# A change to a kernel

A Trainium2 kernel in Tile. Each change is traced through the code before it is run; then its result is given, and at the end why.

## The inputs

From the reference program:

~~~python
D_MODEL = 2048
BATCH = 1
SEQ = 256
DEPTH = 1
HEAD_DIM = 128
BRANCH_WIDTH = D_MODEL // 2
N_BRANCH = 3
PLE_DIM = 256
NORM_EPS = 1e-6
LRU_BLOCK = 64
LRU_BLOCKS = BRANCH_WIDTH // LRU_BLOCK
CONV_WIDTH = 4
LRU_C = 8.0
NSA_HEADS = BRANCH_WIDTH // HEAD_DIM
NSA_KV_HEADS = 2
NSA_GROUP = NSA_HEADS // NSA_KV_HEADS
NSA_KV_WIDTH = NSA_KV_HEADS * HEAD_DIM
CMP_BLOCK = 32
CMP_STRIDE = 16
CMP_HIDDEN = 256
SEL_BLOCK = 64
SEL_TOPK = 16
WINDOW = 512
NSA_Q_BLOCK = 32
FOX_HEADS = BRANCH_WIDTH // HEAD_DIM
FOX_Q_BLOCK = 128
FORGET_BIAS = 3.0
N_IN = sum(size for _, size in IN_SPLITS)
kernel_name = 'hybrid_rglru_nsa_fox_block'
~~~

The reference program's inputs, by name, type and shape:

~~~text
x: float32 [1, 256, 2048]
p: float32 [1, 1, 256, 256]
ln_gain: float32 [1, 2048]
w_in: float32 [1, 2048, 15904]
b_in: float32 [1, 15904]
conv_w: float32 [1, 4, 1024]
conv_b: float32 [1, 1024]
lru_wa: float32 [1, 16, 64, 64]
lru_ba: float32 [1, 1024]
lru_wx: float32 [1, 16, 64, 64]
lru_bx: float32 [1, 1024]
lru_lambda: float32 [1, 1024]
cmp_w1: float32 [1, 2, 4096, 256]
cmp_w2: float32 [1, 2, 256, 128]
cmp_pos: float32 [1, 2, 32, 128]
nsa_q_gain: float32 [1, 128]
nsa_k_gain: float32 [1, 128]
fox_q_gain: float32 [1, 128]
fox_k_gain: float32 [1, 128]
w_branch: float32 [1, 3, 1024, 2048]
w_out: float32 [1, 2048, 2048]
w_ple: float32 [1, 256, 2048]
ple_gain: float32 [1, 2048]
w_ple_gate: float32 [1, 2048, 2048]
~~~

## The kernel

This version passes the check below. Parts that the changes do not touch are left out, as marked.

~~~python
from collections import deque
from contextlib import ExitStack
import numpy as np
import concourse.bass as bass
import concourse.tile as tile
from concourse import mybir
from concourse._compat import with_exitstack
F32 = mybir.dt.float32
R32 = mybir.dt.float32r
AF = mybir.ActivationFunctionType
OP = mybir.AluOpType
AX = mybir.AxisListType
P = 128
D = 2048
S = 256
# ... lines 16 to 25 left out
KT = D // P
# ... lines 27 to 36 left out
for _name, _n in (("ln_gain", 16), ("conv_w", 32), ("conv_b", 8), ("ba", 8), ("bx", 8), ("lam", 8),
                  ("nq", 1), ("nk", 1), ("fq", 1), ("fk", 1), ("pos", 64), ("lru_x", 8), ("cmp", 4),
                  ("lru_gate", 8), ("nsa_gate", 8), ("fox_gate", 8), ("merge", 48), ("ple", 16)):
# ... lines 40 to 48 left out
NSA = [f"nsa{g}{p}{t}" for g in range(2) for p in range(2) for t in range(2)]
ROWS = [
    ("kk", 0, [("k_slc", 0, 256), ("k_win", 0, 256)]),
# ... lines 52 to 55 left out
] + [(nm, c, [(nm, 512 * c, 512)]) for c in range(2) for nm in ("fox_q", "fox_k", "fox_v")]
def segments(cols):
    return [(OFF[nm] + a, n) for nm, a, n in cols]
def plan():
    def item(kind, key, ks, n, src, rows=2, needs=(), starts=(), **more):
        return [dict(kind=kind, key=key, k=i, nk=rows, n=n, src=src, first=i == 0, last=i + rows == ks,
# ... lines 62 to 70 stand in the diff
            yield item("rows", c, KT, sum(m for _, _, m in parts), ("w_in", None, segments(parts)), what=what,
                       boff=sum(m for _, _, ps in ROWS[:r] for _, _, m in ps))
    out = cols("cmp", 0, parts=[("k_cmp", 0, 256), ("v_cmp", 0, 256)]) + cols("lru_x", 0) + cols("lru_x", 1)
# ... lines 74 to 85 stand in the diff
        out += r
    for c in range(12):
        b, j = divmod(c, 4)
# ... lines 89 to 96 stand in the diff
        out += item("gate", (c0, n), KT, n, ("w_ple_gate", None, [(c0, n)]), rows=1024 // n,
                    needs=lambda k: (f"ht{k // 4}",))
    at = 0
    for h in out:
        h["off"] = at
        at += h["nk"] * P * h["n"]
    return out, at
class Clock:
    def __init__(self):
        self.t = {"pe": 0.0, "v": 0.0, "a": 0.0, "g": 0.0, "d": 0.0}
        self.uses = {}
        self.tables = None
    def add(self, which, cost, out, ins, late=0.0):
        start = self.t[which]
        regions = [(out, True)] + [(x, False) for x in ins]
        spans = []
        for ap, writes in regions:
            free = list(ap.ap)[1:]
            lo = ap.offset
            hi = lo + sum(s * (n - 1) for s, n in free)
            name = ap.tensor.name
            spans.append((name, lo, hi, writes))
            for l, h, t, w, e in self.uses.get(name, ()):
                if (writes or w) and l <= hi and lo <= h:
                    start = max(start, t + (0.0 if e == which else 60.0))
        if which == "pe" and start > self.t["pe"] + 100: PRED.append((round(self.t["pe"]), round(start - self.t["pe"]), out.tensor.name))
        end = start + cost
        self.t[which] = end
        low = min(self.t[x] for x in ("pe", "v", "a"))
        for name, lo, hi, writes in spans:
            kept = [u for u in self.uses.get(name, ()) if u[2] > low and not (u[0] >= lo and u[1] <= hi and writes)]
            self.uses[name] = kept + [(lo, hi, end + late, writes, which)]
# ... lines 129 to 132 left out
class Metered:
    def __init__(self, eng, clock, which):
        self.eng, self.clock, self.which = eng, clock, which
    def __getattr__(self, name):
        call, clock, which = getattr(self.eng, name), self.clock, self.which
        def run(out, *args, **kw):
# ... lines 139 to 143 left out
            if name == "dma_start":
                clock.add("d", n * out.shape[0] * 4 / 331.0, out, [], 2000.0)
                return r
            if which == "pe":
                moving = args[1] if name == "matmul" else out
                parts = 1 if moving.dtype == R32 else 2
                cost = parts * max(50.0, n * (1 if name == "transpose" else parts) / 2.4 + 2.5)
            elif which == "a":
                func = args[1]
                tables = {AF.Sigmoid: 1, AF.Sqrt: 2, AF.Exp: 3}.get(func, clock.tables)
                if func == AF.Tanh and clock.tables == 2:
                    tables = 3
                cost = 140.0 + 0.833 * n + (1300.0 if tables != clock.tables else 0.0)
                clock.tables = tables
# ... lines 158 to 160 left out
                cost = 1000.0
            clock.add(which, cost, out, ins)
# ... lines 163 to 169 stand in the diff
        self.most = most
        self.clock = clock
# ... lines 172 to 177 stand in the diff
        self.urgent.append((name, gen))
    def tick(self, hurry=False):
        while len(self.active) < self.most and self.pending:
            self.active.append(self.pending.popleft())
        for group in (self.urgent, self.active):
            for task in list(group):
                if self.clock.behind() > self.slack and not hurry:
                    return
                try:
                    if next(task[1]) and group is self.active:
                        group.remove(task)
                        group.append(task)
                except StopIteration:
                    self.done.add(task[0])
                    group.remove(task)
    def busy(self):
        return bool(self.pending or self.active or self.urgent)
    def take(self, n=1):
        while True:
            ready = [x for x in self.free if x[1] <= self.clock.t["pe"]]
# ... lines 198 to 202 left out
    def back(self, *banks):
        self.free += [(b, self.clock.done()) for b in banks]
    def settle(self):
        t = self.clock.done()
# ... lines 207 to 212 stand in the diff
@with_exitstack
def block_kernel(ctx: ExitStack, tc: tile.TileContext, io):
    nc = tc.nc
    clock = Clock()
    V, A, T, G, Q = (Metered(e, clock, n) for e, n in ((nc.vector, "v"), (nc.scalar, "a"), (nc.tensor, "pe"),
                                                      (nc.gpsimd, "g"), (nc.sync, "d")))
    pool = lambda name, bufs=1, **k: ctx.enter_context(tc.tile_pool(name=name, bufs=bufs, **k))
    cp = pool("cp")
    wp = pool("wp")
    k8 = pool("k8", 11)
    k4 = pool("k4", 5)
    k2 = pool("k2", 13)
    k1 = pool("k1", 10)
    sp = pool("sp", 8)
    pp = pool("pp", 1, space=bass.MemoryType.PSUM)
    dp = pool("dp", 1, space=bass.MemoryType.DRAM)
    ctx.enter_context(tc.manual_schedule())
    uid = [0]
    def nm(s):
        uid[0] += 1
        return f"{s}_{uid[0]}"
    def big(shape, dt=F32, name="b8"):
        return k8.tile(shape, dt, tag="k8", name=nm("k8_" + name))
    def mid(shape, dt=F32, name="b4"):
        return k4.tile(shape, dt, tag="k4", name=nm("k4_" + name))
    def two(shape, dt=F32, name="b2"):
        return k2.tile(shape, dt, tag="k2", name=nm("k2_" + name))
    def one(shape, dt=F32, name="b1"):
        return k1.tile(shape, dt, tag="k1", name=nm("k1_" + name))
    def sml(shape, dt=F32, name="s"):
        return sp.tile(shape, dt, tag="sp", name=nm("sp_" + name))
    def f(ap):
# ... lines 245 to 251 stand in the diff
            V.tensor_tensor(lo, src, f(hi), op=OP.subtract)
        else:
            A.activation(hi, src, AF.Copy, scale=scale)
# ... lines 255 to 262 left out
    for h in halves:
        h["cost"] = h["nk"] * h["n"] * (0.85 if h["kind"] == "cmp" else 2.56)
    def issue(h, k=0, nk=None):
        m, n = h["nk"] * h["n"], h["n"]
        nk = nk or h["nk"]
        if k == 0:
            h["raw"] = wp.tile([P, 1024], F32, tag="raw", bufs=RAW, name=nm("raw"))
        Q.dma_start(h["raw"][:, k * n:(k + nk) * n],
                    bass.AP(tensor=wsrc.tensor, offset=wsrc.offset + h["off"] + k * n, ap=[[m, P], [1, nk * n]]))
    def cut(h, k=0, nk=None):
        m, n = h["nk"] * h["n"], h["n"]
        nk = nk or h["nk"]
        if k == 0:
            h["whl"] = [wp.tile([P, 1024], R32, tag=x, bufs=AHEAD + 1, name=nm(x)) for x in ("wh", "wl")]
        wh, wl = h["whl"]
        ks = slice(k * n, (k + nk) * n)
# ... lines 279 to 282 left out
    def by_rows(h, x):
        if h["first"]:
            turn[0] ^= 1
        n = h["n"]
        out = [mains[2 * turn[0] + t][:, :n] for t in range(NT)]
        for k in range(h["nk"]):
            hi, lo = x(h["k"] + k)
            a, z = h["first"] and k == 0, h["last"] and k == h["nk"] - 1
            for t in range(NT):
                ts = slice(t * P, (t + 1) * P)
                mm3(out[t], hi[:, ts], lo[:, ts], h["wh"][:, k, :], h["wl"][:, k, :], a, z)
        return out
    def by_cols(h, x):
        if h["first"]:
            turn[0] ^= 1
        nct = h["n"] // P
        out = [mains[2 * turn[0] + c // 2][:, (c % 2) * S:(c % 2 + 1) * S] for c in range(nct)]
        for k in range(h["nk"]):
            hi, lo = x(h["k"] + k)
            a, z = h["first"] and k == 0, h["last"] and k == h["nk"] - 1
            for c in range(nct):
                cs = slice(c * P, (c + 1) * P)
                mm3(out[c], h["wh"][:, k, cs], h["wl"][:, k, cs], hi, lo, a and c % 2 == 0, z and c % 2 == min(1, nct - 1))
        return out
    def banks_of(h):
        nct = h["n"] // P
        return [(mains[2 * turn[0] + q][:, :min(2, nct - 2 * q) * S], 2 * q, min(2, nct - 2 * q))
                for q in range((nct + 1) // 2)]
    def halves_of(pairs_):
        return lambda k: (pairs_[k // 8][0][:, k % 8, :], pairs_[k // 8][1][:, k % 8, :])
    st = {}
    xT = [big([P, 8, S], name="xT") for _ in range(2)]
    cst = cp.tile([P, N_CST], F32, name="cst")
    vec = cp.tile([P, N_VEC], F32, name="vec")
    def x_pair(i):
        return xT[i // 4][:, 2 * (i % 4):2 * (i % 4) + 2, :]
    A.dma_start(vec, io["vec"])
# ... lines 320 to 325 left out
    A.dma_start(cst, io["cst"])
# ... lines 327 to 330 left out
    def vcol(name, i=0):
        return vec[:, VEC[name] + i:VEC[name] + i + 1]
    e_dram = dp.tile([P, KT, S], F32, name="e_dram")
# ... lines 334 to 338 left out
    for _ in range(WARM):
        T.matmul(banks[0][:, :P], ones, ones, start=True, stop=True)
    def rsqrt(out, ss, n):
        V.tensor_scalar(out, ss, 1.0 / n, EPS, op0=OP.mult, op1=OP.add)
        rows, m = out.shape[0], out.shape[1]
        G.tensor_tensor(out, out, half_n[:rows, :m], op=OP.pow)
    def softplus(out, x, n):
        a, b, c, d = (sml([P, n], name="spl") for _ in range(4))
        V.scalar_tensor_tensor(a, x, -1.0, x, op0=OP.mult, op1=OP.max)
        A.activation(a, a, AF.Exp, scale=-1.0)
        V.tensor_scalar(b, a, 2.0, None, op0=OP.add)
        V.reciprocal(b, b)
        V.tensor_tensor(a, a, b, op=OP.mult)
        V.tensor_tensor(b, a, a, op=OP.mult)
# ... lines 353 to 355 left out
        V.scalar_tensor_tensor(c, c, 1.0, a, op0=OP.add, op1=OP.mult)
        V.tensor_scalar(d, x, 0.0, None, op0=OP.max)
        V.scalar_tensor_tensor(out, c, 2.0, d, op0=OP.mult, op1=OP.add)
    def squares(x, acc, first):
        if first:
            A.activation(acc, x, AF.Square)
        else:
            sq = two([P, 2, S], name="sq")
            A.activation(sq, x, AF.Square)
            V.tensor_tensor(acc, acc, sq, op=OP.add)
    def row_scales(name, acc):
        b, = yield from side.take()
        for t in range(NT):
            for i in range(2):
                T.matmul(banks[b][:, 2 * t:2 * t + 2], acc[:, i, t * P:(t + 1) * P], ones[:, :2],
                         start=i == 0, stop=i == 1)
        yield True
        r = sml([P, 4], name="rsc")
        rsqrt(r, banks[b][:, :4], D)
        dg = one([P, S], name="dg")
        for t in range(NT):
# ... lines 377 to 383 stand in the diff
        st[name] = out
    hn = [(big([P, 8, S], R32, name="hnh"), big([P, 8, S], R32, name="hnl")) for _ in range(2)]
    spc = cp.tile([P, 8], F32, name="spc")
    spn = cp.tile([P, 8], F32, name="spn")
    gqn = cp.tile([P, 1], F32, name="gqn")
    gqf = cp.tile([P, 1], F32, name="gqf")
    bg = cp.tile([P, NT, 24], F32, name="bg")
    ff = cp.tile([P, NT, 8], F32, name="ff")
    cq = cp.tile([P, NT, 8], F32, name="cq")
    vch, vcl = (cp.tile([NCMP, 2, P], R32, name=n) for n in ("vch", "vcl"))
    xacc = two([P, 2, S], name="xacc")
    def hn_first(i, ks=range(2)):
        hi, lo = (t[:, 2 * (i % 4):2 * (i % 4) + 2, :] for t in hn[i // 4])
        for k in ks:
            split(hi[:, k, :], lo[:, k, :], x_pair(i)[:, k, :], vcol("ln_gain", 2 * i + k))
    def hn_scale(i):
        for k in range(2):
            x = x_pair(i)[:, k, :]
            V.scalar_tensor_tensor(x, x, vcol("ln_gain", 2 * i + k), st["rs"], op0=OP.mult, op1=OP.mult)
    def hn_again(i):
        split(*(t[:, 2 * (i % 4):2 * (i % 4) + 2, :] for t in hn[i // 4]), x_pair(i))
    def vec_task():
# ... lines 406 to 411 left out
        V.tensor_scalar(spc, spc, 8.0, None, op0=OP.mult)
        V.tensor_scalar(gqn, vcol("nq"), SCALE, None, op0=OP.mult)
        V.tensor_scalar(gqf, vcol("fq"), SCALE, None, op0=OP.mult)
# ... lines 415 to 441 stand in the diff
            t = one([P, S], name="th")
            x = dst[:, k0 + c, :]
            A.activation(t, ps, AF.Tanh, bias=hb, scale=0.5)
            A.activation(x, ps, AF.Identity, bias=hb, scale=0.5)
            V.scalar_tensor_tensor(x, t, 1.0, x, op0=OP.add, op1=OP.mult)
            if c % 2:
# ... lines 448 to 454 stand in the diff
        wd = mid([P, 2, 2, P], name="wd")
        G.dma_start(wd, io["wd"][:, 2 * i:2 * i + 2])
        for c in range(2):
            ct = 2 * i + c
            V.tensor_scalar(uc[:, c, :], u[:, ct, :], vcol("conv_w", 4 * ct + 3), vcol("conv_b", ct),
                            op0=OP.mult, op1=OP.add)
            for s in (1, 2, 3):
                V.scalar_tensor_tensor(uc[:, c, s:], u[:, ct, :S - s], vcol("conv_w", 4 * ct + 3 - s),
# ... lines 463 to 466 left out
        wds = mid([P, 2, 2, 2, P], R32, name="wds")
        wdh, wdl = wds[:, 0], wds[:, 1]
        split(wdh, wdl, wd)
        yield from side.settle()
        bs = yield from side.take(2)
        for c in range(2):
# ... lines 473 to 478 stand in the diff
            ct = 2 * i + c
            A.activation(rec[:, c, :], banks[bs[c]][:, :S], AF.Sigmoid, bias=vcol("ba", ct))
            A.activation(inp[:, c, :], banks[bs[c]][:, S:], AF.Sigmoid, bias=vcol("bx", ct))
        side.back(*bs)
        yield True
        for c in range(2):
            ct = 2 * i + c
            A.activation(th[:, c, :], rec[:, c, :], AF.Tanh, scale=spc[:, ct:ct + 1])
        for c in range(2):
            ct = 2 * i + c
            A.activation(rec[:, c, :], rec[:, c, :], AF.Exp, scale=spn[:, ct:ct + 1])
        V.tensor_tensor(inp, inp, uc, op=OP.mult)
        yield True
        A.activation(uc, rec, AF.Square)
        V.scalar_tensor_tensor(th, uc, 1.0, th, op0=OP.add, op1=OP.mult)
        yield True
        A.activation(th, th, AF.Sqrt)
        V.tensor_tensor(th, th, inp, op=OP.mult)
        yield True
# ... lines 498 to 503 stand in the diff
        for ap, c, m in banks:
            x = dst[:, c:c + m, :]
            V.tensor_tensor(x, ap.rearrange("p (a s) -> p a s", s=S),
                            st["rs"][:, None, :].to_broadcast([P, m, S]), op=OP.mult)
            for i in range(c, c + m):
                A.activation(dst[:, i, :], dst[:, i, :], AF.Identity, bias=vcol(name, k0 + i))
            yield True
    def cmp_task(banks):
        z = mid([P, 4, S], name="zc")
        yield from unscaled(banks, z, "cmp", 0)
        side.done.add("cmpz")
        st["xs"] = []
        for kv in range(2):
            x = mid([P, NR, 2 * NCMP], name="xf")
            src = z[:, 2 * kv:2 * kv + 2, :]
            win = bass.AP(tensor=src.tensor, offset=src.offset,
# ... lines 520 to 524 left out
            xs = big([P, NR, 4 * NCMP], R32, name="xs")
            split(xs[:, :, :2 * NCMP], xs[:, :, 2 * NCMP:], x)
            st["xs"].append(xs)
            yield True
    def cmp_end():
        b = st["cmpb"]
        w2 = two([P, 2, 2, P], name="w2")
        G.dma_start(w2, io["w2"])
        hs = two([4 * NCMP, 512], name="hs")
        A.activation(hs, banks[b][:4 * NCMP, :], AF.Copy)
        yield from side.settle()
        for q in range(4):
            T.matmul(banks[b][:, q * 32:q * 32 + 30], hs[:, q * P:(q + 1) * P], sel[:4 * NCMP, :], start=True, stop=True)
        yield True
        hp = banks[b][:, :4 * 32].rearrange("p (q i) -> p q i", q=4)[:, :, :30]
        hid, sg = (one([P, 4, 30], name="hid") for _ in range(2))
        A.activation(sg, hp, AF.Tanh, scale=0.5)
        V.tensor_scalar(sg, sg, 1.0, 0.5, op0=OP.add, op1=OP.mult)
        V.tensor_tensor(hid, hp, sg, op=OP.mult)
        yield from side.settle()
        for q in range(2):
            T.matmul(banks[b][:30, 128:256], hid[:, q, :], w2[:, 0, q, :], start=q == 0, stop=q == 1)
        for g in range(2):
            for q in range(2):
                T.matmul(banks[b][:NCMP, 256 + g * P:256 + (g + 1) * P], hid[:, 2 + q, g * NCMP:(g + 1) * NCMP],
                         w2[:, 1, q, :], start=q == 0, stop=q == 1)
        yield True
        split(vch, vcl, banks[b][:NCMP, 256:512].rearrange("p (g d) -> p g d", g=2))
        ss, kc = sml([P, 1], name="kcs"), one([P, P], name="kc")
        A.activation(kc[:30, :], banks[b][:30, 128:256], AF.Square, accum_out=ss[:30, :])
        rsqrt(ss[:30, :], ss[:30, :], HD)
        yield True
        V.tensor_scalar(kc[:30, :], banks[b][:30, 128:256], ss[:30, :], None, op0=OP.mult)
        yield from side.settle()
        T.transpose(banks[b][:, :30], kc[:30, :], ident[:30, :30])
        yield True
        src = banks[b][:, :30].rearrange("p (g i) -> p g i", g=2)
        yield from side.wait("kk")
        split(st["kh"][:, :, 256:256 + NCMP], st["kl"][:, :, 256:256 + NCMP], src, vcol("nk"))
        side.back(b)
        yield True
    def norm_rows(z, n, dst):
        m = n // P
        ss = sml([P, NT, m], name="nss")
        for t in range(NT):
            junk = two([P, m, P], name="junk")
            A.activation(junk.rearrange("p h d -> p (h d)"), z[t], AF.Square)
            V.tensor_reduce(ss[:, t, :], junk, axis=AX.X, op=OP.add)
        yield True
        flat = ss.rearrange("p t h -> p (t h)")
        rsqrt(flat, flat, HD)
        yield True
        for t in range(NT):
            V.tensor_tensor(dst(t), z[t].rearrange("p (h d) -> p h d", h=m),
                            ss[:, t, :, None].to_broadcast([P, m, P]), op=OP.mult)
        yield True
    def kk_task(z):
        zn = [two([P, 4, P], name="zn") for _ in range(NT)]
        yield from norm_rows(z, 512, lambda t: zn[t])
        yield from side.settle()
        for sw in range(2):
            b, = yield from side.take()
            for g in range(2):
                for t in range(NT):
                    c = g * S + (1 - t if sw else t) * P
                    T.transpose(banks[b][:, c:c + P], zn[t][:, 2 * sw + g, :], ident)
            yield True
            c = 0 if sw else 272
            split(st["kh"][:, :, c:c + S], st["kl"][:, :, c:c + S], banks[b].rearrange("p (g k) -> p g k", g=2),
                  vcol("nk"))
            side.back(b)
            yield True
    def nsa_task(g, pr, t):
        yield from side.wait(f"q{g}", "kks", "cmpend", "vec")
        heads = [4 * g + 2 * pr, 4 * g + 2 * pr + 1]
# ... lines 600 to 605 stand in the diff
        yield True
        qh, ql = one([P, 2, P], R32, name="qh"), one([P, 2, P], R32, name="ql")
        split(qh, ql, banks[b][:, :S].rearrange("p (a q) -> p a q", a=2), gqn)
        side.back(b)
        yield from side.settle()
        m, s = sml([P, 2, 3], name="m"), sml([P, 2, 3], name="sm")
        pc = sml([P, 2, 16], name="pc")
        p = mid([P, 2, 2, n * P], name="prob")
        def soft(a, sc):
            for i, (o, x, msk) in enumerate(zip((pc[:, a, :], p[:, a, 0, :], p[:, a, 1, :]), sc,
                                                (cmask[:, t, :], mask[:, P * (2 - n):2 * P], mask[:, P:P + n * P]))):
                V.tensor_tensor_reduce(o, x, msk, -1.0, FLOOR, OP.add, OP.min, m[:, a, i:i + 1])
            for i, o in enumerate((pc[:, a, :], p[:, a, 0, :], p[:, a, 1, :])):
                A.activation(o, o, AF.Exp, bias=m[:, a, i:i + 1], scale=-1.0, accum_out=s[:, a, i:i + 1])
        if t == 0:
# ... lines 621 to 624 left out
            for a in range(2):
                x = banks[bs[a]]
                soft(a, (x[:, 128:144], x[:, 144:272], x[:, :128]))
                side.back(bs[a])
                yield True
        else:
            for a in range(2):
                b0, b1 = yield from side.take(2)
                mm3(banks[b0][:, :272], qh[:, a, :], ql[:, a, :], kh[:, g, :272], kl[:, g, :272], True, True)
                mm3(banks[b1][:, :256], qh[:, a, :], ql[:, a, :], kh[:, g, 272:], kl[:, g, 272:], True, True)
                yield True
# ... lines 636 to 641 stand in the diff
        V.tensor_tensor(s6, s6, bg[:, t, 3 * heads[0]:3 * heads[0] + 6], op=OP.mult)
        for a in range(2):
# ... lines 644 to 649 stand in the diff
        for a in range(2):
            for i in range(2 * n):
                c = i % n * P
                T.transpose(at[a][:, i * P:(i + 1) * P], p[:, a, i // n, c:c + P], ident)
        yield True
        pth, ptl = mid([P, 2 * n, 2, P], R32, name="pth"), mid([P, 2 * n, 2, P], R32, name="ptl")
# ... lines 656 to 662 stand in the diff
        yield True
        pch, pcl = one([16, 2, P], R32, name="pch"), one([16, 2, P], R32, name="pcl")
        split(pch, pcl, banks[b][:16, 256:512].rearrange("p (a q) -> p a q", a=2))
        yield from side.settle()
        out = banks[b][:, :S]
        for i in range(2 * n):
            sw, blk = divmod(i, n)
            blk = n - 1 - blk if sw else blk
            rh = pth[:, i].rearrange("p a q -> p (a q)")
            rl = ptl[:, i].rearrange("p a q -> p (a q)")
# ... lines 673 to 678 stand in the diff
                        st["gn"][:, heads[0]:heads[0] + 2, t * P:(t + 1) * P], op=OP.mult)
        side.back(b)
        yield True
    def forget_task():
        yield from side.wait("vec")
        x, lf = sml([P, 2 * 8], name="nf"), sml([P, 2 * 8], name="lf")
        V.tensor_scalar(x, ff.rearrange("p t h -> p (t h)"), -1.0, None, op0=OP.mult)
        softplus(lf, x, 16)
        yield from side.settle()
# ... lines 688 to 693 left out
        G.dma_start(c_dram, c)
        yield from side.settle()
# ... lines 696 to 699 left out
        side.back(b)
        yield True
    def fox_task(h):
# ... lines 703 to 709 stand in the diff
        for i, x in enumerate((fq, fk)):
# ... lines 711 to 713 left out
        qh, ql, kh, kl = (one([P, S], R32, name="fx") for _ in range(4))
        split(qh, ql, banks[b][:, :S], gqf)
        split(kh, kl, banks[b][:, S:], vcol("fk"))
        side.back(b)
        yield from side.settle()
# ... lines 719 to 721 left out
        bias = two([P, 3 * P], name="fbias")
# ... lines 723 to 728 stand in the diff
        for t in range(NT):
            V.tensor_tensor_reduce(p[:, cols[t]], banks[b][:, cols[t]], bias[:, cols[t]], -1.0, FLOOR,
# ... lines 731 to 737 stand in the diff
            V.tensor_scalar(p[:, cols[t]], p[:, cols[t]], s[:, t:t + 1], None, op0=OP.mult)
        vh, vl = (one([P, S], R32, name="fx") for _ in range(2))
        split(vh, vl, fv[:, h].rearrange("p t d -> p (t d)"))
        yield from side.settle()
# ... lines 742 to 744 left out
        yield True
# ... lines 746 to 755 stand in the diff
        yield True
# ... lines 757 to 762 stand in the diff
            if gate is not None:
                V.tensor_tensor(s, s, gate[:, i:i + 2, :], op=OP.mult)
            split(yh[:, i:i + 2, :], yl[:, i:i + 2, :], s)
            side.done.add(f"{name}{i // 2}")
# ... lines 767 to 774 stand in the diff
            side.urge(name, y_split(name, st["qn"].rearrange("p h t q -> p h (t q)"), NSA))
        else:
            side.urge(name, y_split(name, st["fq"].rearrange("p h t q -> p h (t q)"),
                                    [f"fox{q}" for q in range(8)] + ["gf0", "gf1"], st["gf"]))
    def split_cols(name, dst, src, j, scale=None):
# ... lines 780 to 783 left out
    def rows_chunk(h, out):
        what, c, n, bias = h["what"], h["key"], h["n"], st["bias"]
        if what == "fox_v":
            if c == 0:
                st["fv"] = big([P, 8, NT, P], name="fv")
            for t in range(NT):
                V.tensor_tensor(st["fv"][:, 4 * c:4 * c + 4, t, :], out[t].rearrange("p (h d) -> p h d", h=4),
                                bias.rearrange("p (h d) -> p h d", h=4), op=OP.add)
            side.done.add(f"fv{c}")
            return
        z = [two([P, 512], name="z") for _ in range(NT)]
        for t in range(NT):
            V.tensor_tensor(z[t][:, :n], out[t], bias[:, :n], op=OP.add)
        if what == "kk":
            kk = big([P, 2, 2, 2 * S + 16], R32, name="kk")
            st["kh"], st["kl"] = kk[:, 0], kk[:, 1]
# ... lines 800 to 806 stand in the diff
                st["vh"], st["vl"] = vv[:, 0], vv[:, 1]
            for t in range(NT):
                split(st["vh"][:, c, t], st["vl"][:, c, t], z[t][:, :256].rearrange("p (g d) -> p g d", g=2))
                b = bg[:, t, 16 * c:16 + 8 * c]
                A.activation(b, z[t][:, 256:272 - 8 * c], AF.Tanh, scale=0.5)
# ... lines 812 to 815 left out
                side.add("forget", forget_task())
# ... lines 817 to 823 stand in the diff
        else:
# ... lines 825 to 831 stand in the diff
    def cols_chunk(h, out):
        what, c = h["what"], h["key"]
        if what == "cmp":
            side.urge("cmpx", cmp_task(banks_of(h)))
            reader[turn[0]] = "cmpz"
        elif what == "lru_x":
            if c == 0:
                st["u"] = big([P, 8, S], name="u")
            read_by(f"lru_x{c}", unscaled(banks_of(h), st["u"][:, 4 * c:4 * c + 4, :], "lru_x", 4 * c))
        else:
            key = {"lru_gate": "gl", "nsa_gate": "gn", "fox_gate": "gf"}.get(what)
            if key:
                if c == 0:
                    st[key] = big([P, 8, S], name=key)
                read_by(f"{key}{c}", silu_cols(st[key], 4 * c, out, what))
                if what == "lru_gate":
                    if c == 0:
                        st["yl"] = big([P, 8, S], name="yl")
                    side.add(f"lru{2 * c}", lru_task(2 * c))
                    side.add(f"lru{2 * c + 1}", lru_task(2 * c + 1))
                return
            st["mg"] = mg = [two([P, 2, S], name="mg") for _ in range(2)]
            for i, ps in enumerate(out):
                A.activation(mg[i // 2][:, i % 2, :], ps, AF.Tanh, bias=vcol("merge", 4 * c + i), scale=0.5)
    def proj_chunk(h):
        b, j = divmod(h["key"], 4)
        if b == 0 and j == 0:
            st["merged"] = [big([P, 8, S], name="merged") for _ in range(2)]
        for ap, c, _ in banks_of(h):
# ... lines 861 to 882 left out
    def gate_chunk(h):
        c0, n = h["key"]
# ... lines 885 to 888 left out
            V.scalar_tensor_tensor(s, s, 1.0, st["ec"][:, c:c + m, :].rearrange("p a s -> p (a s)"),
                                   op0=OP.add, op1=OP.mult)
            V.tensor_tensor(s, s, st["h"][k // 8][:, k % 8:k % 8 + m, :].rearrange("p a s -> p (a s)"), op=OP.add)
            Q.dma_start(io["out"][:, k:k + m, :], s.rearrange("p (a s) -> p a s", s=S))
    def before(h):
        if h["kind"] == "rows":
            st["bias"] = b = wp.tile([P, 512], F32, tag="bias", bufs=1, name=nm("bias"))
# ... lines 896 to 901 left out
        elif h["kind"] == "gate":
            c0, n = h["key"]
# ... lines 904 to 906 left out
    def need(h):
        wait = list(h["needs"])
        if h["first"] and h["kind"] != "cmp":
            if reader[turn[0] ^ 1]:
                wait.append(reader[turn[0] ^ 1])
            reader[turn[0] ^ 1] = None
        for name in wait:
            n = 0
            while name not in side.done:
                n += 1
                assert n < 2000, name
                clock.t["pe"] += 200.0
                side.tick(True)
            if n:
                STALLS.append((h["kind"], h["key"], h["k"], name, n))
# ... lines 922 to 928 left out
    for i, h in enumerate(halves):
        while issued <= i + (4 if i < 8 else LOADS) and issued < len(halves):
# ... lines 931 to 936 left out
        while ready <= i + (2 if i < 8 else AHEAD) and ready < len(halves):
            cut(halves[ready])
            ready += 1
        if i < 8:
            squares(x_pair(i), xacc, i == 0)
        if i == 8:
            side.urge("rs", row_scales("rs", xacc))
        kind = h["kind"]
# ... lines 945 to 950 stand in the diff
            out = by_cols(h, halves_of(hn))
        elif kind == "rows":
            out = by_rows(h, halves_of(hn))
        elif kind == "proj":
            by_cols(h, lambda k: (st["ys"][0][:, k, :], st["ys"][1][:, k, :]))
        elif kind == "out":
            by_cols(h, halves_of(st["mt"]))
        elif kind == "gate":
            by_cols(h, halves_of(st["ht"]))
        else:
            kv = h["key"]
            if h["first"] and kv == 0:
                st["cmpb"] = side.free.pop(0)[0]
            for k in range(h["nk"]):
                for q, w in enumerate((h["wh"], h["wl"])):
                    T.matmul(banks[st["cmpb"]][:4 * NCMP, kv * HID:(kv + 1) * HID], st["xs"][kv][:, h["k"] + k, :],
                             w[:, k, :], start=h["first"] and k == 0 and q == 0 and kv == 0,
                             stop=h["last"] and k == h["nk"] - 1 and q == 1 and kv == 1)
            if h["last"] and kv == 1:
                side.add("cmpend", cmp_end())
# ... lines 971 to 978 stand in the diff
                rows_chunk(h, out)
            elif kind == "proj":
                proj_chunk(h)
            elif kind == "out":
                out_chunk(h)
            elif kind == "gate":
                gate_chunk(h)
        if h["kind"] != "ple" and halves[min(i + 6, len(halves) - 1)]["kind"] == "ple" and "pT" not in st:
            st["pT"] = pT = two([P, 2, S], name="pT")
            G.dma_start(pT, io["pT"])
# ... lines 989 to 1004 stand in the diff
AHEAD = 3
WARM = 8
LIMIT = 2000.0
MOST, MARGIN, CUT, SPARE = 3, 800.0, 1250.0, 1500.0
def stream(arrays):
    parts = []
    for h in plan()[0]:
        name, i, seg = h["src"]
        w = arrays[name] if i is None else arrays[name][i]
        rows = slice(h["k"] * P, (h["k"] + h["nk"]) * P)
        w = np.concatenate([w[rows, a:a + m] for a, m in seg], axis=1)
        parts.append(w.reshape(h["nk"], P, h["n"]).transpose(1, 0, 2).ravel())
    return np.concatenate(parts)
# ... lines 1018 to 1029 left out
def kernel(x, p, ln_gain, w_in, b_in, conv_w, conv_b, lru_wa, lru_ba, lru_wx, lru_bx, lru_lambda,
           cmp_w1, cmp_w2, cmp_pos, nsa_q_gain, nsa_k_gain, fox_q_gain, fox_k_gain, w_branch, w_out,
           w_ple, ple_gain, w_ple_gate):
# ... lines 1033 to 1036 left out
    bias = lambda nm, n: col(a(b_in)[OFF[nm]:OFF[nm] + n])
# ... lines 1038 to 1071 left out
~~~

## The check

Each version is built for the chip and then run in the instruction-level simulator with its race detector on. The run must end, and the outputs must be finite and agree with the reference within bounds. A version can fail by a data race, a semaphore race, a deadlock, NaN or inf, wrong values, a read of memory that it has not written, or a refusal by the build. The simulator fills memory that was never written with NaN and refuses most reads of bytes that still belong to an earlier tile. Tile gives a tile its slot at its first write; tiles of one tag take their slots in the order in which the code first writes them, while other ready work may be reordered; a deadlock over slots is found when the kernel is built. The race detector takes semaphore waits and drains, with what follows from them, as order. Queue order serves between TensorE's matmuls and transposes, except in the row-tile case below; on another engine it does not order a compute instruction's write after an earlier compute instruction's read, whatever the distance. It also counts as data races, when nothing orders them, two engines on one PSUM bank and 32-partition quadrant, reads included; two matmuls from different row tiles of one tiling mode into one bank and quadrant; and two Pool instructions in which different Q7 cores both read or both write the same 16 partitions, the cores being counted from each operand's start partition. A wait on an engine's compute instruction covers its earlier compute instructions. Most reads of SBUF or PSUM bytes last written under another tensor's name are refused, padding included.

## Change 1, to the kernel above

~~~diff
--- before.py
+++ after.py
@@ -62,9 +62,9 @@
                      starts=starts if i == 0 else (),
                      needs=needs(i) if callable(needs) else needs if i == 0 else (), **more)
                 for i in range(0, ks, rows)]
-    def cols(what, c, starts=(), parts=None):
+    def cols(what, c, starts=(), parts=None, needs=()):
         parts = parts or [(what, 512 * c, 512)]
-        return item("cols", c, KT, 512, ("w_in", None, segments(parts)), what=what, starts=starts)
+        return item("cols", c, KT, 512, ("w_in", None, segments(parts)), what=what, starts=starts, needs=needs)
     def rows(first, last):
         for r in range(first, last):
             what, c, parts = ROWS[r]
@@ -74,12 +74,11 @@
     base = cols("lru_gate", 0) + cols("lru_gate", 1)
     for r in rows(0, 3):
         base += r
-    for j in range(4):
-        base += item("ple", j, 2, 512, ("w_ple", None, [(512 * j, 512)]))
     cmp = [h for kv in range(2) for h in item("cmp", kv, NR, HID, ("cmp_w1", kv, [(0, HID)]), rows=4,
                                               needs=("cmpx",))]
     for i in range(0, len(base), 2):
-        out += base[i:i + 2] + cmp[i // 2:i // 2 + 1]
+        j = (i - C0) // 2
+        out += base[i:i + 2] + (cmp[j:j + 1] if j >= 0 else [])
     for c, r in enumerate(rows(3, 5)):
         out += r + cols("nsa_gate", c)
     for r in rows(5, len(ROWS)):
@@ -89,8 +88,10 @@
         out += cols("merge", c, starts=(f"ysplit{b}",) if j == 0 else ())
         out += item("proj", c, 8, 512, ("w_branch", b, [(512 * j, 512)]),
                     needs=lambda k, b=b: (f"ysplit{b}{k // 2}",))
+        if 0 <= c - PLE < 4:
+            out += item("ple", c - PLE, 2, 512, ("w_ple", None, [(512 * (c - PLE), 512)]))
         if c == 3:
-            out += cols("fox_gate", 0) + cols("fox_gate", 1)
+            out += cols("fox_gate", 0, needs=[f"fox{i}" for i in range(8)]) + cols("fox_gate", 1)
     for j in range(4):
         out += item("out", j, KT, 512, ("w_out", None, [(512 * j, 512)]), needs=lambda k: (f"mt{k // 4}",))
     for c0, n in ((0, 512), (512, 512), (1024, 512), (1536, 256), (1792, 128), (1920, 128)):
@@ -163,7 +164,7 @@
             return r
         return run
 class Side:
-    def __init__(self, banks, most, clock):
+    def __init__(self, banks, most, clock, rooms):
         self.pending = deque()
         self.active = []
         self.urgent = []
@@ -172,6 +173,7 @@
         self.free = [(b, 0.0) for b in banks]
         self.done = set()
         self.slack = 0.0
+        self.rooms = dict(rooms)
     def add(self, name, gen):
         self.pending.append((name, gen))
     def urge(self, name, gen):
@@ -207,6 +209,13 @@
         yield True
         while self.clock.t["pe"] < t:
             yield False
+    def room(self, **need):
+        while any(self.rooms[k] < n for k, n in need.items()):
+            yield False
+        self.give(**{k: -n for k, n in need.items()})
+    def give(self, **back):
+        for k, n in back.items():
+            self.rooms[k] += n
     def wait(self, *names):
         while not all(n in self.done for n in names):
             yield False
@@ -245,7 +254,7 @@
         return ap.bitcast(F32)
     mains = [pp.tile([P, 512], F32, name=f"main{i}") for i in range(4)]
     banks = [pp.tile([P, 512], F32, name=f"bank{i}") for i in range(4)]
-    side = Side(range(4), MOST, clock)
+    side = Side(range(4), MOST, clock, ROOMS)
     def split(hi, lo, src, scale=None):
         if scale is None:
             A.activation(hi, src, AF.Copy)
@@ -377,7 +386,6 @@
             V.tensor_scalar(dg[:, t * P:(t + 1) * P], ident, r[:, 2 * t:2 * t + 1], None, op0=OP.mult)
         yield True
         T.matmul(banks[b][:, S:], ones, dg, start=True, stop=True)
-        yield True
         out = one([P, S], name="rs")
         V.tensor_copy(out, banks[b][:, S:])
         side.back(b)
@@ -415,27 +423,26 @@
         yield True
     def ple_chunk(h):
         j = h["key"]
+        e = mid([P, 4, S], name="e")
+        for ap, c, m in banks_of(h):
+            A.activation(e[:, c:c + m, :].rearrange("p a s -> p (a s)"), ap, AF.Copy)
         if j == 0:
-            st["e"] = [big([P, 8, S], name="e") for _ in range(2)]
-        for ap, c, m in banks_of(h):
-            k = 4 * (j % 2) + c
-            A.activation(st["e"][j // 2][:, k:k + m, :].rearrange("p a s -> p (a s)"), ap, AF.Copy)
-    def ple_task():
-        e = st["e"]
-        acc = two([P, 2, S], name="eacc")
-        for k in range(0, KT, 2):
-            squares(e[k // 8][:, k % 8:k % 8 + 2, :], acc, k == 0)
+            st["eacc"] = two([P, 2, S], name="eacc")
+        side.urge(f"ple{j}", ple_task(j, e))
+    def ple_task(j, e):
+        yield True
+        G.dma_start(e_dram[:, 4 * j:4 * j + 4, :], e)
+        for k in (0, 2):
+            squares(e[:, k:k + 2, :], st["eacc"], j == 0 and k == 0)
             yield True
-        yield from side.settle()
-        yield from row_scales("ers", acc)
-        for k in range(KT):
-            x = e[k // 8][:, k % 8, :]
-            V.scalar_tensor_tensor(x, x, vcol("ple", k), st["ers"], op0=OP.mult, op1=OP.mult)
-            if k % 2:
-                yield True
-        for i in range(2):
-            G.dma_start(e_dram[:, 8 * i:8 * i + 8, :], e[i])
-        yield True
+        if j == 3:
+            yield from side.settle()
+            yield from row_scales("ers", st["eacc"])
+    def ple_scale(h):
+        c0, n = h["key"]
+        for k in range(n // P):
+            x = st["ec"][:, k, :]
+            V.scalar_tensor_tensor(x, x, vcol("ple", c0 // P + k), st["ers"], op0=OP.mult, op1=OP.mult)
     def silu_cols(dst, k0, out, name):
         for c, ps in enumerate(out):
             hb = vcol(name, k0 + c)
@@ -448,7 +455,7 @@
                 yield True
     def lru_task(i):
         yield from side.wait("vec", "lru_x0", "lru_x1", f"gl{i // 2}")
-        yield True
+        yield from side.room(k2=4, k4=2)
         u, g = st["u"], st["gl"]
         uc, ucl = two([P, 2, S], name="uc"), two([P, 2, S], R32, name="ucl")
         uch = two([P, 2, S], R32, name="uch")
@@ -473,6 +480,7 @@
             for q in range(2):
                 mm3(banks[bs[c]][:, q * S:(q + 1) * S], wdh[:, c, q, :], wdl[:, c, q, :],
                     uch[:, c, :], ucl[:, c, :], True, True)
+        side.give(k4=2)
         yield True
         rec, inp, th = (two([P, 2, S], name="lru") for _ in range(3))
         for c in range(2):
@@ -498,6 +506,7 @@
         for c in range(2):
             V.tensor_tensor_scan(inp[:, c, :], rec[:, c, :], th[:, c, :], 0.0, op0=OP.mult, op1=OP.add)
         V.tensor_tensor(st["yl"][:, 2 * i:2 * i + 2, :], inp, g[:, 2 * i:2 * i + 2, :], op=OP.mult)
+        side.give(k2=4)
         yield True
     def unscaled(banks, dst, name, k0):
         yield from side.wait("rs", "vec")
@@ -600,6 +609,7 @@
         qn, kh, kl, vh, vl = st["qn"], st["kh"], st["kl"], st["vh"], st["vl"]
         n = t + 1
         yield from side.settle()
+        yield from side.room(k1=2, k4=1)
         b, = yield from side.take()
         for a in range(2):
             T.transpose(banks[b][:, a * P:(a + 1) * P], qn[:, heads[a], t, :], ident)
@@ -636,6 +646,7 @@
                 soft(a, (banks[b0][:, 256:272], banks[b1][:, :256], banks[b0][:, :256]))
                 side.back(b0, b1)
                 yield True
+        side.give(k1=2)
         s6 = s.rearrange("p a w -> p (a w)")
         V.tensor_scalar(s6, s6, 1e-30, None, op0=OP.max)
         V.reciprocal(s6, s6)
@@ -644,6 +655,7 @@
             V.tensor_scalar(pc[:, a, :], pc[:, a, :], s[:, a, 0:1], None, op0=OP.mult)
             for w in range(2):
                 V.tensor_scalar(p[:, a, w, :], p[:, a, w, :], s[:, a, 1 + w:2 + w], None, op0=OP.mult)
+        yield from side.room(k4=2)
         yield from side.settle()
         bs = yield from side.take(n)
         at = [banks[bs[0]][:, :256], banks[bs[0]][:, 256:]] if t == 0 else [banks[x] for x in bs]
@@ -656,7 +668,9 @@
         for a in range(2):
             split(pth[:, :, a, :], ptl[:, :, a, :], at[a].rearrange("p (i q) -> p i q", q=P))
         side.back(*bs)
-        yield True
+        side.give(k4=1)
+        yield True
+        yield from side.room(k1=2)
         b, = yield from side.take()
         for a in range(2):
             T.transpose(banks[b][:16, 256 + a * P:256 + (a + 1) * P], pc[:, a, :], ident)
@@ -673,6 +687,7 @@
             mm3(out, vh[:, sw, blk, g, :], vl[:, sw, blk, g, :], rh, rl, i == 0, False)
         mm3(out, vch[:, g, :], vcl[:, g, :], pch[:NCMP].rearrange("p a q -> p (a q)"),
             pcl[:NCMP].rearrange("p a q -> p (a q)"), False, True)
+        side.give(k1=2, k4=2)
         yield True
         yield from side.wait(f"gn{g}")
         V.tensor_tensor(qn[:, heads[0]:heads[0] + 2, t, :], out.rearrange("p (a q) -> p a q", a=2),
@@ -703,7 +718,7 @@
         c = h // 4
         yield from side.wait(f"fq{c}", f"fk{c}", f"fv{c}", "forget", "vec")
         fq, fk, fv = st["fq"], st["fk"], st["fv"]
-        yield True
+        yield from side.room(k1=5, k2=2)
         nck = one([P, S], name="nck")
         G.dma_start(nck, bass.AP(tensor=c_dram.tensor, offset=c_dram.offset + h * S, ap=[[0, P], [1, S]]))
         b, = yield from side.take()
@@ -723,6 +738,7 @@
         V.scalar_tensor_tensor(bias[:, :P], nck[:, :P], cq[:, 0, h:h + 1], mask[:, P:2 * P], op0=OP.add, op1=OP.add)
         V.scalar_tensor_tensor(bias[:, P:], nck, cq[:, 1, h:h + 1], mask[:, :S], op0=OP.add, op1=OP.add)
         yield True
+        side.give(k1=5)
         p = two([P, 3 * P], name="fprob")
         m, s = sml([P, 2], name="fm"), sml([P, 2], name="fs")
         cols = (slice(0, P), slice(P, 3 * P))
@@ -731,7 +747,9 @@
                                    OP.add, OP.min, m[:, t:t + 1])
             A.activation(p[:, cols[t]], p[:, cols[t]], AF.Exp, bias=m[:, t:t + 1], scale=-1.0, accum_out=s[:, t:t + 1])
         side.back(b)
-        yield True
+        side.give(k2=1)
+        yield True
+        yield from side.room(k1=2, k2=2)
         V.tensor_scalar(s, s, 1e-30, None, op0=OP.max)
         V.reciprocal(s, s)
         for t in range(NT):
@@ -746,10 +764,12 @@
         pth, ptl = two([P, 3 * P], R32, name="fpth"), two([P, 3 * P], R32, name="fptl")
         split(pth, ptl, banks[b][:, :3 * P])
         side.back(b)
+        side.give(k2=1)
         yield from side.settle()
         b, = yield from side.take()
         mm3(banks[b][:, :S], vh[:, :P], vl[:, :P], pth[:, :S], ptl[:, :S], True, False)
         mm3(banks[b][:, P:S], vh[:, P:], vl[:, P:], pth[:, S:], ptl[:, S:], False, True)
+        side.give(k1=2, k2=2)
         yield True
         A.activation(fq[:, h].rearrange("p t d -> p (t d)"), banks[b][:, :S], AF.Copy)
         side.back(b)
@@ -757,6 +777,8 @@
     def y_split(name, src, names, gate=None):
         yield from side.wait(*names)
         yield True
+        if "ys" not in st:
+            st["ys"] = (big([P, 8, S], R32, name="yh"), big([P, 8, S], R32, name="yl"))
         yh, yl = st["ys"]
         for i in range(0, 8, 2):
             s = src[:, i:i + 2, :]
@@ -767,8 +789,7 @@
             yield True
     def start(name):
         if name == "ysplit0":
-            st["ys"] = (big([P, 8, S], R32, name="yh"), big([P, 8, S], R32, name="yl"))
-            side.urge(name, y_split(name, st["yl"], [f"lru{q}" for q in range(4)]))
+            side.urge(name, y_split(name, st["yl"], [f"lru{q}" for q in range(4)] + NSA))
             for hh in range(8):
                 side.add(f"fox{hh}", fox_task(hh))
         elif name == "ysplit1":
@@ -800,7 +821,7 @@
             for x in (kk[:, 0], kk[:, 1]):
                 V.memset(f(x[:, :, 256 + NCMP:272]), 0.0)
             side.done.add("kk")
-            side.add("kks", kk_task(z))
+            side.urge("kks", kk_task(z))
         elif what == "vs":
             if c == 0:
                 vv = big([P, 2, 2, NT, 2, P], R32, name="vv")
@@ -817,7 +838,7 @@
         elif what == "nsa_q":
             if c == 0:
                 st["qn"] = big([P, 8, NT, P], name="qn")
-            side.add(f"q{c}", norm_rows(z, 512, lambda t: st["qn"][:, 4 * c:4 * c + 4, t, :]))
+            side.urge(f"q{c}", norm_rows(z, 512, lambda t: st["qn"][:, 4 * c:4 * c + 4, t, :]))
             for pr in range(2):
                 for t in range(NT):
                     side.add(f"nsa{c}{pr}{t}", nsa_task(c, pr, t))
@@ -825,7 +846,7 @@
             key = "fq" if what == "fox_q" else "fk"
             if c == 0:
                 st[key] = big([P, 8, NT, P], name=key)
-            side.add(f"{key}{c}", norm_rows(z, 512, lambda t: st[key][:, 4 * c:4 * c + 4, t, :]))
+            side.urge(f"{key}{c}", norm_rows(z, 512, lambda t: st[key][:, 4 * c:4 * c + 4, t, :]))
     def read_by(name, gen):
         side.urge(name, gen)
         reader[turn[0]] = name
@@ -945,6 +966,8 @@
         need(h)
         if h["first"]:
             before(h)
+        if kind == "gate" and h["k"] == h["nk"]:
+            ple_scale(h)
         if kind == "ple":
             by_cols(h, lambda k: (pTh[:, k, :], pTl[:, k, :]))
         elif kind == "cols":
@@ -971,8 +994,6 @@
         if h["last"]:
             if kind == "ple":
                 ple_chunk(h)
-                if h["key"] == 3:
-                    side.add("ple", ple_task())
             elif kind == "cols":
                 cols_chunk(h, out)
             elif kind == "rows":
@@ -989,16 +1010,21 @@
         if halves[min(i + 3, len(halves) - 1)]["kind"] == "ple" and "pTs" not in st:
             st["pTs"] = pTh, pTl = two([P, 2, S], R32, name="pTh"), two([P, 2, S], R32, name="pTl")
             split(pTh, pTl, st["pT"])
-        if 15 <= i < 23:
-            hn_scale(i - 15)
-        if 17 <= i < 25:
-            hn_again(i - 17)
+        for j in range(8):
+            if i == SC[0] + int(SC[2] * j):
+                hn_scale(j)
+            if i == SC[1] + int(SC[2] * j):
+                hn_again(j)
         for name in h["starts"]:
             start(name)
         ahead = [x["cost"] for x in halves[i + 1:i + 6]]
         side.slack = LIMIT if True else min([sum(ahead[:j + 1]) - j * CUT for j in range(1, len(ahead))] or [1e9]) - SPARE
         side.tick()
     assert not side.busy()
+PLE = 6
+ROOMS = dict(k1=9, k2=7, k4=5)
+C0 = 4
+SC = (16, 18, 1.5)
 STALLS = []
 PRED = []
 RAW, LOADS = 4, 5
~~~

### Trace

1. The hunks in order:
- `cols` gains `needs`.
- `ple` items leave `base`, and `cmp` halves start at `C0`.
- `ple` goes after proj 6..9, and `fox_gate` 0 needs fox0..fox7.
- `Side` gets `rooms`, `room` and `give`.
- `row_scales` loses one yield.
- `ple_chunk`, `ple_task` and `ple_scale` use a k4 tile `e`, a k2 tile `eacc`, `e_dram`, `ec` and `ers`.
- lru, nsa and fox tasks take and give rooms for tags k1, k2 and k4.
- `ys` (k8) is allocated inside `y_split`, and `ysplit0` also waits for `NSA`.
- The `kks`, `q`, `fq` and `fk` tasks become urgent.
- `ple_scale` is called in the gate loop.
- `hn_scale` and `hn_again` follow `SC`.

2. Does moving `cmp` drop a half? `base` has 16 lru_gate halves plus 3 rows of 8, so 40 halves and 20 pairs. `j = (i - 4) // 2` gives -2, -1, 0 for i = 0, 2, 4, and 17 for i = 38. Slots 0..17 exist. With CMP_BLOCK 32 rows of 128 and rows=4, there are 8 halves per kv, 16 in all. NR's own line is left out, but the old 22 slots and the shapes fit 32. None is lost.

3. Does a lru_gate half read an `hn` pair before it is rescaled, or is a pair rewritten too early? cmp takes halves 0..7, lru_x0 8..15 and lru_x1 16..23. Pair j must be rewritten after half 16+j and before the gate reads it, at 24+j or later.
- `hn_scale` runs at 16, 17, 19, 20, 22, 23, 25, 26.
- `hn_again` runs at 18, 19, 21, 22, 24, 25, 27, 28.
- First trip: j=0 at 18, after 16 and before 24.
- Middle: j=4 at 24, after 20. Pair 4 is read at half 28.
- Last: j=7 at 28. lru_x1 read pair 7 at 23, and the gate reads it after the first cmp at half 30, so at 32.

Each scale precedes its split, and at most two splits fall between reads. The values are right.

4. `hn_scale(0)` at 16 reads `st["rs"]`. `row_scales` is urged at i == 8 and has one yield fewer, with the use one half later. `T.matmul(banks[b][:, S:], ones, dg...)` is directly followed by `V.tensor_copy(out, banks[b][:, S:])`. That is a same-tile dependency between TensorE and VectorE, and Tile inserts the wait. The removed yield carried no semaphore.

5. Is `e` written and read in order? `ple_chunk` fills `e` from both banks at once, before the turn can come back. The urgent task then issues `G.dma_start(e_dram[:, 4*j:4*j+4, :], e)` and squares k = 0 and 2. j=0 writes columns 0..3 and j=3 writes 12..15, so all 16 are written. `eacc` is initialised only by j=0, k=0, and later tasks come a merge and a proj later, behind it in `urgent`. The unscaled `e` goes to DRAM before squares touch only `acc` and `sq`, so nothing disturbs it.

6. Is the scaling complete? `ple_scale` fires at `h["k"] == h["nk"]`: nk is 2 for n=512, 4 for 256 and 8 for 128, and k takes each of these values once. It scales `n // P` columns of `ec` with `vcol("ple", c0 // P + k)`. For c0=1920 that is column 15, the last. `gate_chunk` reads `ec` at the last half, afterwards. The load of `ec` is on left-out lines of `before`. Its DRAM dependency is on the `e_dram` writes that it overlaps, and every e write was issued long before the gates. `ers` is the same per-token factor as before, applied later to the same product.

7. Rooms: can generators block each other? nsa holds k4=1 and asks for 2. Three tasks hold 3 of 5, leaving 2, so one proceeds and then gives 1. Its later `room(k1=2)` comes after it gave 2. fox holds k2=1 and asks for 2; three such hold 3 of 7. A fox task that holds k1=5 needs only a bank before giving it back. lru takes k2=4 and k4=2 in one request and asks for no more. All `room` calls come with banks returned by `side.back`. No cycle is found.

8. Do rooms match tile lives?
- lru: uc, ucl, uch, then rec, inp and th after the matmuls' last reads of ucl and uch, so at most 4.
- nsa: qh and ql are two k1; p is one k4; pth and ptl two more. `give(k4=1)` follows the transposes of p.
- fox: nck plus four halves is 5 k1; bias and p are 2 k2; pth and ptl are two more, with vh and vl two k1.

Each give comes after the last access is issued. Short-lived `th` fits the tenth k1 slot against rooms of 9. For k2, 7 of 13 leave 6 for z, zn, junk, mg and the like.

9. k4 for `e`: rooms claim all 5, and `e` is outside them. proj 0 requires `ysplit0`, which now requires every NSA task, and lru is finished too. The ple chunks come at c=6..9, so rooms for k4 are empty. For k1, `fox_gate` 0 demands all fox tasks, so `ers` and `dg` have slots.

10. k8 has 11 slots. At the split of `yl`: hn 4, yl, qn, fq, fk, fv, ys 2, making 11. At proj 0 yl is dead and merged[0] makes 11. merged[1] is needed at proj 2: hn 4, qn, fq, ys 2 and merged 2 are 10. If fk and fv are both still in use, that is 12, which would be a slot cycle. At gf, with fox finished by the new need, hn 4, ys 2, merged 2, qn, fq and gf are exactly 11.

11. Is fox finished by proj 2? The fox tasks are queued at the first half of merge 0, and there are 36 halves up to the end of proj 2, with one tick each or more under `need`. Eight tasks, three active, at about ten to twelve steps each come near 30 to 36 ticks. Waits for `ysplit0` and its parts add hurried ticks, but leftover NSA tasks also use these. k1=5 of 9 lets only one fox task at a time in the first stage. The print does not settle this; it is the narrow place. Removing the two `big` e tiles lightens k8 but does not change this count.

12. Moving `ys` does not change its slot order, since a slot is given at the first write. `y_split` 1 and 2 find the same tiles, and Tile orders the overwrites behind the projection's reads.

13. Bank for cmp: `side.free.pop(0)` now runs at half 30. lru0 waits for `gl0`, which follows half 32, so no lru task holds banks and the pop succeeds.

14. No certain fault is found. The riskiest access is the first write of merged[1] in k8 while fox still reads fk and fv. The new explicit fox need covers only the later gf, so some risk of a slot deadlock stays. Otherwise the indices, values and order hold, and a pass is the forecast.

Verdict before the run: it passes the check (chance of passing: 66 in 100).

### Result

The version deadlocked.

~~~text
DeadlockException: Deadlock detected!
Tile bias_596_4070 (needed by I-4071, InstDMACopy from kernel.py::140) is waiting for a slot of tag 'bias' of pool 'wp' (bufs=1); all of that tag's slots are held by bias_555_3832.
Tile k8_fv_592_4055 (needed by I-4056, InstTensorTensor from kernel.py::140) is waiting for a slot of tag 'k8' of pool 'k8' (bufs=11); all of that tag's slots are held by k8_fk_551_3825, k8_fq_512_3592, k8_gn_395_2863, k8_hnh_7_125, k8_hnh_9_127, k8_hnl_10_128, k8_hnl_8_126, k8_kk_236_1890, k8_qn_356_2545, k8_vv_285_2145, k8_yl_140_1291.
Tile raw_600_4111 (needed by I-4112, InstDMACopy from kernel.py::140) is waiting for a slot of tag 'raw' of pool 'wp' (bufs=4); all of that tag's slots are held by raw_582_4000, raw_589_4037, raw_593_4064, raw_597_4085.
If the tiles on a line above must be live at the same time, raise bufs= for their tag or give some of them another tag.
  line 1094, in kernel: with tile.TileContext(nc) as tc:
~~~

## Trying a fix

The k8 line says `fv`'s first write finds 11 slots held: four `hn`, `yl`, `qn`, `fq`, `fk`, and `kk`, `vv`, `gn`. The last three serve only NSA tasks, so some were unfinished when `fox_v` 0 ended; their later reads stand behind that Vector write. The bias and raw lines follow from it. Step 10 counted k8 only after NSA. `room(k4=2)` likely set it off: with three tasks holding one `p` each, only two of five rooms remain, so the second stages run nearly one by one. A repair must finish NSA before `fv` is written; a need on `fox_v` 0 does so without more SBUF. The same slip waits at proj 2, where `fk` and `fv` beside `merged[1]` would make 12 (steps 10 and 11), so it needs fox.

~~~diff
--- before.py
+++ after.py
@@ -70,4 +70,5 @@
             what, c, parts = ROWS[r]
             yield item("rows", c, KT, sum(m for _, _, m in parts), ("w_in", None, segments(parts)), what=what,
+                       needs=NSA if (what, c) == ("fox_v", 0) else (),
                        boff=sum(m for _, _, ps in ROWS[:r] for _, _, m in ps))
     out = cols("cmp", 0, parts=[("k_cmp", 0, 256), ("v_cmp", 0, 256)]) + cols("lru_x", 0) + cols("lru_x", 1)
@@ -88,5 +89,6 @@
         out += cols("merge", c, starts=(f"ysplit{b}",) if j == 0 else ())
         out += item("proj", c, 8, 512, ("w_branch", b, [(512 * j, 512)]),
-                    needs=lambda k, b=b: (f"ysplit{b}{k // 2}",))
+                    needs=lambda k, b=b: (f"ysplit{b}{k // 2}",)
+                    + tuple(f"fox{q}" for q in range(8) if c == 2 and k == 0))
         if 0 <= c - PLE < 4:
             out += item("ple", c - PLE, 2, 512, ("w_ple", None, [(512 * (c - PLE), 512)]))
~~~

With NSA finished, `kk`, `vv` and `gn` are dead: `fv` makes 9 tiles and the two `ys` make 11. `merged[0]` replaces `yl` at 11; with fox finished at proj 2, `merged[1]` makes 10 and `gf` 11. The awaited tasks depend only on earlier work, so the hurried ticks should end. The risk is another slot cycle in k1, k2 or sp, caused by the moved tasks or hidden until now behind `fv`. A pass is more likely than not. Chance of passing: 70 in 100.

The patched version passed the check.

The run confirms that the two needs together remove the deadlock; it ran on no chip. The patch cures the fault, but NSA tasks can no longer be issued among the halves of `fox_v` 0, nor fox tasks among those of proj 2. No run tested the proj 2 need alone, nor that `room(k4=2)` is the slow part. "A repair must finish NSA" is too strong: the message itself offers more `bufs` or another tag. The lines of `proj_chunk` that write `merged` are left out, so the counts at proj 0 and proj 2 rest on an inference about where its two tiles are first written.

## Why change 1 failed

A slot frees only after its holder's last access. The last read of `gn` is a Vector instruction, written after the blocked write of `fv`. Those of `kk` and `vv` are matmuls on TensorE, held up through what they, or the TensorE instructions written before them, wait for. That `manual_schedule` keeps the written order on an engine, so that these reads cannot pass the blocked write, is inferred from the message. Before the change no `need` tied `fox_v` to NSA; only the pace of the ticks kept them in order. The lru rooms and the four ple halves taken out ahead likely also cost that margin.

On a chip. The build stops while the instructions are being ordered, so no program exists and nothing reaches a chip.

The trace in hindsight. Step 10 began its count at the split of `yl`. That sum holds there, since `ysplit0` now waits for every NSA task, but the point lies past the first write of `fv`. Counting at the first write of `st["fv"]`, in `rows_chunk`, would have shown 12 tiles for 11 slots while NSA is unfinished.

Step 9 rightly used the new wait on NSA, but that wait acts only at proj 0, after `fox_v`. Step 7's "No cycle is found" concerned rooms among tasks; it did not ask how throttling delays the last reads of k8 tiles.

The risk in steps 10, 11 and 14, `merged[1]` against `fk` and `fv`, comes later in the program. The patched version closes it with a need at proj 2, though no run showed that it would have struck. Step 14 was wrong to call it the riskiest access: `fv` is written earlier and found no slot.

To carry over. When a change throttles or reorders background tasks under a manual schedule, count the live tiles of each tag at every first write, in the main stream and in the tasks. For each slot relied on, check that the holder's last read is issued earlier; an explicit wait secures this, while the pace of the ticks secures it only until the pace changes.
